# A change to a kernel

A Trainium2 kernel in Tile for eight cores. Each change is traced through the code before it is run; then its result is given, and at the end why.

## The inputs

From the reference program:

~~~python
D_MODEL = 1024
BATCH = 1
SEQ = 2048
DEPTH = 1
PLE_DIM = 256
EXPAND = 2
D_MIX = EXPAND * D_MODEL
GLA_WIDTH = D_MIX // 2
GLA_HEADS = 4
GLA_KEY_WIDTH = GLA_WIDTH // 2
GLA_HEAD_K = GLA_KEY_WIDTH // GLA_HEADS
GLA_HEAD_V = GLA_WIDTH // GLA_HEADS
GLA_GATE_RANK = 16
GLA_GATE_NORMALIZER = 16.0
GLA_CHUNK = 64
SSD_WIDTH = D_MIX - GLA_WIDTH
SSD_HEAD_DIM = 64
SSD_HEADS = SSD_WIDTH // SSD_HEAD_DIM
SSD_GROUPS = 2
SSD_HEADS_PER_GROUP = SSD_HEADS // SSD_GROUPS
SSD_STATE = 128
SSD_CONV = 4
SSD_CHUNK = 64
SSD_CONV_DIM = SSD_WIDTH + 2 * SSD_GROUPS * SSD_STATE
EPS = 1e-6
SPLIT_SIZES = (GLA_KEY_WIDTH, GLA_KEY_WIDTH, GLA_WIDTH, GLA_WIDTH, GLA_GATE_RANK, SSD_WIDTH, SSD_CONV_DIM, SSD_HEADS)
D_IN_PROJ = sum(SPLIT_SIZES)
kernel_name = 'hymba_gla_ssd_hybrid_block'
_first_inputs = setup_float32
_narrow_inputs = setup_float32
~~~

The reference program's inputs, by name, type and shape, before any split over the cores:

~~~text
x: bfloat16 [1, 2048, 1024]
p: bfloat16 [1, 1, 2048, 256]
norm_w: bfloat16 [1, 1024]
w_in: bfloat16 [1, 1024, 5664]
gla_gate_up: bfloat16 [1, 16, 512]
gla_gate_b: bfloat16 [1, 512]
gla_norm_w: bfloat16 [1, 256]
conv_w: bfloat16 [1, 4, 1536]
conv_b: bfloat16 [1, 1536]
dt_bias: bfloat16 [1, 16]
a_log: bfloat16 [1, 16]
d_skip: bfloat16 [1, 16]
ssd_norm_w: bfloat16 [1, 1024]
w_out: bfloat16 [1, 2048, 1024]
w_pe: bfloat16 [1, 256, 1024]
w_pe_gate: bfloat16 [1, 1024, 1024]
pe_norm_w: bfloat16 [1, 1024]
final_norm_w: bfloat16 [1024]
~~~

## The kernel

This version passes the check below. Parts that the changes do not touch are left out, as marked.

~~~python
import numpy as np
import ml_dtypes
import concourse.bass as bass
from concourse import mybir
from concourse.libnrt import PhysicalAddress, get_dma_mask_from_physical, logical_to_physical_core_id
from concourse.kernels.custom_comms.operand import DstId, remote_transfer
BF = mybir.dt.bfloat16
F32 = mybir.dt.float32
AF = mybir.ActivationFunctionType
OP = mybir.AluOpType
AX = ("core_a", "core_b", "hbm")
EPS = 1e-6
ALL = [list(range(8))]
def input_shard_spec():
    return {"x": (None, AX, None), "p": (None, None, AX, None)}
def _consts():
    t = np.arange(128)
    ident = np.eye(128)
    m1 = (t[:, None] > t[None, :]).astype(np.float32)
    m2 = (t[:, None] <= t[None, :]).astype(np.float32)
    lo = (t <= 63).astype(np.float32)
    m2c = m2 - lo[:, None]
    ones = np.ones((128, 128))
    ext = np.stack([np.ones(128), lo], 1)
    return np.concatenate([ident, m1, m2, m2c, ones, ext], 1).astype(ml_dtypes.bfloat16)
def _plan(parity):
    phys = [logical_to_physical_core_id(lg, parity, trn_type="TRN2") for lg in range(128)]
    out = {}
    for lg, ps in enumerate(phys):
# ... lines 30 to 42 left out
        out[ps] = (rank, peers, masks, to_root)
    return out
def kernel(tc, ins, outs):
    nc = tc.nc
    V, S, G, T, SY = nc.vector, nc.scalar, nc.gpsimd, nc.tensor, nc.sync
# ... lines 48 to 51 left out
    with ExitStack() as es:
# ... lines 53 to 57 left out
        ddp = es.enter_context(tc.tile_pool(name="ddp", bufs=1, space=bass.MemoryType.DRAM))
        pj = es.enter_context(tc.psum_pool(name="pj", bufs=4))
        pw = es.enter_context(tc.psum_pool(name="pw", bufs=2))
        def pst(shape, dt=F32):
            return pj.tile(shape, dt, name="ps", tag="pj")
        ident_t = cp.tile([128, 128], BF, name="ident")
        cst = cp.tile([128, 514], BF, name="cst")
# ... lines 65 to 67 left out
        x = cp.tile([128, 2, 1024], BF, name="x")
        win = ins["w_in"][0].rearrange("(k p) n -> p k n", p=128)
        wv = [wp.tile([128, 8, 512], BF, name="wv0", offset=2 * 8192)]
        vec = lambda n: ins[n][0].rearrange("(b p) -> b p", p=128)
        rown = cp.tile([8, 128], BF, name="rown")
# ... lines 73 to 77 left out
        for k in range(0, 8, 2):
            SY.dma_start(out=wv[0][:, k:k + 2], in_=win[:, k:k + 2, 1024:1536])
        nhalf = cp.tile([128, 4], F32, name="nhalf")
        G.memset(nhalf[:], -0.5)
        epsc = cp.tile([128, 4], F32, name="epsc")
        G.memset(epsc[:], EPS)
        wrm = cp.tile([128, 512], BF, name="wrm")
        V.memset(wrm[:], 1.0)
        rowc = cp.tile([60, 128], BF, name="rowc")
        rowm = cp.tile([18, 128], BF, name="rowm")
        gup = cp.tile([17, 512], BF, name="gup")
        warm = cp.tile([128, 4], F32, name="warm")
        dtb = cp.tile([128, 16], BF, name="dtb")
        alg = cp.tile([128, 16], BF, name="alg")
        w_sm = cp.tile([128, 8, 32], BF, name="w_sm")
        def wload(src, name, slot):
            w = wp.tile([128, 8, 512], BF, name=name, offset=slot * 8192)
            SY.dma_start(out=w[:], in_=src)
            return w
        wk = wp.tile([128, 8, 512], BF, name="wk", offset=0)
        def wk_load(hf):
            SY.dma_start(out=wk[:, :, hf * 256:(hf + 1) * 256], in_=win[:, :, 512 + hf * 256:768 + hf * 256])
        wk_load(0)
        SY.dma_start(out=w_sm[:, :, 0:16], in_=win[:, :, 3072:3088])
        SY.dma_start(out=w_sm[:, :, 16:32], in_=win[:, :, 5648:5664])
        SY.dma_start(out=gup[0:16, :], in_=ins["gla_gate_up"][0])
        SY.dma_start(out=gup[16:17, :], in_=ins["gla_gate_b"][0:1, :])
        wk_load(1)
        SY.dma_start(out=cst[:], in_=cst_d[:, 128:642])
        SY.dma_start(out=dtb[:], in_=ins["dt_bias"][0:1, :].partition_broadcast(128))
        SY.dma_start(out=alg[:], in_=ins["a_log"][0:1, :].partition_broadcast(128))
        SY.dma_start(out=rowc[0:48, :], in_=ins["conv_w"][0].rearrange("j (b p) -> (j b) p", p=128))
        SY.dma_start(out=rowc[48:60, :], in_=vec("conv_b"))
        wx = [None] * 3
        def xload(i):
            wx[i] = wload(win[:, :, 4112 + i * 512:4112 + (i + 1) * 512], f"wx{i}", (4, 5, 1)[i])
        xload(0)
        wv.append(wload(win[:, :, 1536:2048], "wv1", 3))
        dsk = cp.tile([128, 16], BF, name="dsk")
        SY.dma_start(out=dsk[:], in_=ins["d_skip"][0:1, :].partition_broadcast(128))
        SY.dma_start(out=rowm[0:8, :], in_=vec("pe_norm_w"))
        SY.dma_start(out=rowm[8:16, :], in_=vec("ssd_norm_w"))
        SY.dma_start(out=rowm[16:18, :], in_=vec("gla_norm_w"))
        swr = cp.tile([128, 1024], BF, name="swr")
        gwr = cp.tile([128, 256], BF, name="gwr")
        fnw = cp.tile([128, 1024], BF, name="fnw")
        uT = cp.tile([128, 8, 260], BF, name="uT")
        pows = {}
        def rstd(ss, n, w, tag):
            rs = tq.tile([128, w], F32, name="rs" + tag, tag=f"rs{w}")
            G.tensor_tensor(ss[0:n, 0:w], ss[0:n, 0:w], epsc[0:n, 0:w], op=OP.add)
            pows[tag] = G.tensor_tensor(rs[0:n, :], ss[0:n, 0:w], nhalf[0:n, 0:w], op=OP.pow)
            return rs
        def sumsq(srcs, n, width, tag):
            ss = tq.tile([128, 4], F32, name="ss" + tag, tag="ss", bufs=4)
            for i, s_ in enumerate(srcs):
                junk = tp.tile([128, 1024], BF, name="junk", tag="jk", bufs=2)
                S.activation(junk[0:n, 0:s_.shape[-1]], s_, AF.Square, scale=width ** -0.5, accum_out=ss[0:n, i:i + 1])
            return ss
        coln = cp.tile([128, 8], F32, name="coln")
        colc = cp.tile([128, 60], F32, name="colc")
        colm = cp.tile([128, 18], F32, name="colm")
        nw, pnw, sw, gw = coln[:], colm[:, 0:8], colm[:, 8:16], colm[:, 16:18]
        def columns(rows, n, *dsts):
            pc = pst([128, 1024], BF)
            T.transpose(pc[:, 0:n], rows[:], ident[0:n, 0:n])
            for d, lo, hi in dsts:
                op = V.tensor_copy(d[:], pc[:, lo:hi])
            return op
        order = tc.manual_schedule(engines={mybir.EngineType.Activation, mybir.EngineType.DVE, mybir.EngineType.Pool,
                                            mybir.EngineType.PE})
        order.__enter__()
        uh = cp.tile([3, 1024], BF, name="uh")
        zero = cp.tile([3, 1024], BF, name="zero")
# ... lines 152 to 154 left out
        gl = cp.tile([17, 256], BF, name="gl")
        G.memset(gl[:], 1.0)
        an = cp.tile([128, 16], F32, name="an")
        S.activation(warm[:], nhalf[:], AF.Softplus)
        wps = pw.tile([128, 1024], F32, name="psw", tag="pw")
        def warm_up(n):
            for _ in range(n):
                T.matmul(wps[:, 0:512], wrm[:, 0:128], wrm[:], start=True, stop=True)
        xTn = wp.tile([128, 8, 256], BF, name="xTn", offset=6 * 8192)
        v = cp.tile([128, 2, 1024], BF, name="v")
        rss, sss = [], []
        junks = [tp.tile([128, 1024], BF, name="junk", tag="jk", bufs=2) for c in range(2)]
        own = lambda k: uT[:, k, 4:260]
        tok = lambda k, c: uT[:, k, 4 + c * 128:132 + c * 128]
        def square(c):
            ss = tq.tile([128, 4], F32, name=f"ssx{c}", tag="ss", bufs=4)
            n = (512, 1024)[c]
            S.activation(junks[c][:, 0:n], x[:, c, 0:n], AF.Square, scale=1.0 / 32, accum_out=ss[:, 0:1])
            if c == 0:
                V.scalar_tensor_tensor(junks[c][:, 512:1024], x[:, c, 512:1024], 1.0 / 1024, x[:, c, 512:1024],
                                       op0=OP.mult, op1=OP.mult, accum_out=ss[:, 1:2])
            sss.append(ss)
        def mean(c):
            ss = sss[c]
            if c == 0:
                V.tensor_scalar(ss[:, 1:2], ss[:, 1:2], ss[:, 0:1], EPS, op0=OP.add, op1=OP.add)
            else:
                V.tensor_scalar(ss[:, 1:2], ss[:, 0:1], EPS, None, op0=OP.add)
            rs = tq.tile([128, 1], F32, name=f"rsx{c}", tag="rs1")
            G.tensor_tensor(rs[:], ss[:, 1:2], nhalf[:, 0:1], op=OP.pow)
            rss.append(rs)
        def x_turn(c):
            pss_ = []
            for lo, hi in ((0, 5), (5, 8)):
                ps = pst([128, hi - lo, 128], BF)
                for k in range(lo, hi):
                    T.transpose(ps[:, k - lo, :], x[:, c, k * 128:(k + 1) * 128], ident)
                pss_.append(ps)
            return pss_
        def x_evac(c, pss_):
            ts = slice(c * 128, c * 128 + 128)
            V.tensor_tensor(xTn[:, 0:5, ts], pss_[0][:], nw[:, 0:5].unsqueeze(2).to_broadcast([128, 5, 128]), op=OP.mult)
            for k in range(5, 8):
                S.activation(xTn[:, k, ts], pss_[1][:, k - 5, :], AF.Copy, scale=nw[:, k:k + 1])
        vps = {}
        def vfirst(c, *ks):
            if c not in vps:
                vps[c] = pst([128, 512])
            for k in ks:
                T.matmul(vps[c][:], xTn[:, k, c * 128:c * 128 + 128], wv[0][:, k, :], start=(k == 0), stop=(k == 7))
            if ks[-1] == 7:
                S.activation(v[:, c, 0:512], vps[c][:], AF.Copy, scale=rss[c][:])
        dgs, rps = {}, {}
        def r_diag(c):
            dg = dgs[c] = tp.tile([128, 2, 128], BF, name=f"dg{c}", tag="gt", bufs=4)
            V.tensor_scalar(dg[:, 0], ident, rss[c][:], None, op0=OP.mult)
            V.scalar_tensor_tensor(dg[:, 1], ident, rss[c][:], dg[:, 0], op0=OP.mult, op1=OP.subtract)
        def r_spread(c):
            rps[c] = pst([128, 128])[:] if c else wps[:, 512:640]
            for i in range(2):
                T.matmul(rps[c], wrm[:, 0:128], dgs[c][:, i], start=(i == 0), stop=(i == 1))
        def u_of(c, lo):
            V.tensor_tensor(uT[:, lo:lo + 4, 4 + c * 128:132 + c * 128], xTn[:, lo:lo + 4, c * 128:c * 128 + 128],
                            rps[c].unsqueeze(1).to_broadcast([128, 4, 128]), op=OP.mult)
# ... lines 219 to 243 left out
        uedge = tp.tile([128, 1024], BF, name="uedge", tag="t2")
# ... lines 245 to 254 left out
        ec.wait_inc(ec.sems[0], 2, acquire=[uh[:]], expected_ns=2500)
        edge.__exit__(None, None, None)
        seg = [wp.tile([128, 2, 16, 64], F32, name=f"seg{c}", offset=(7 + c) * 8192) for c in range(2)]
        for c in range(2):
            G.memset(seg[c][64:128, 0], 0.0)
        cbias = lambda b: colc[:, 48 + b:49 + b]
        kmm = [None] * 8
        def kproj(n):
            for _ in range(n):
                h, k = divmod(len(kmm), 8)
                kmm.append(T.matmul(kps[:, h // 2, h % 2, :], wk[:, k, h * 128:(h + 1) * 128], own(k), start=(k == 0), stop=(k == 7)))
        kps = pw.tile([128, 1024], F32, name="psw", tag="pw")[:].rearrange("p (a h t) -> p a h t", a=2, h=2)
        psm = pw.tile([128, 1024], F32, name="psw", tag="pw")[:, 0:64].rearrange("p (c h) -> p c h", c=2)
# ... lines 268 to 273 left out
        glt = cp.tile([128, 2, 16], BF, name="glt")
        V.tensor_copy(glt[:], psm[:, :, 0:16])
        dv = cp.tile([128, 2, 16], F32, name="dv")
        dt = cp.tile([128, 2, 16], F32, name="dt")
        abf = cp.tile([128, 2, 16], BF, name="abf")
        la = cp.tile([128, 2, 512], BF, name="la")
# ... lines 280 to 293 left out
        V.scalar_tensor_tensor(abf[:], dt[:], -1.0, an[:].unsqueeze(1).to_broadcast([128, 2, 16]),
                               op0=OP.mult, op1=OP.mult)
        order.__exit__(None, None, None)
        early = tc.manual_schedule(engines={mybir.EngineType.PE, mybir.EngineType.SP})
        early.__enter__()
        columns(rowc, 60, (colc, 0, 60))
        kproj(8)
        ee = cp.tile([128, 2, 4, 256], BF, name="ee", tag="ee")
        eq, ek = ee[:, 0], ee[:, 1]
        gx = cp.tile([128, 2, 4, 2], F32, name="gx")
        psx = pst([128, 2, 4, 2])
        for c in range(2):
            for h in range(4):
                T.matmul(psx[:, c, h, :], la[:, c, h * 128:(h + 1) * 128], ext, start=True, stop=True)
        V.tensor_scalar(gx[:], psx[:], -1.0 / 16, None, op0=OP.mult)
        psc = pw.tile([128, 1024], F32, name="psw", tag="pw")
        for c in range(2):
# ... lines 311 to 315 left out
        g_lm = cp.tile([128, 2, 4], F32, name="g_lm")
        g_el = cp.tile([128, 2, 4], F32, name="g_el")
        g_em = cp.tile([128, 2, 4], F32, name="g_em")
        g_c1 = cp.tile([128, 4], F32, name="g_c1")
        V.tensor_tensor(g_lm[:], gx[:, :, :, 0], gx[:, :, :, 1], op=OP.subtract)
        S.activation(g_lm[:], g_lm[:], AF.Exp)
        S.activation(g_el[:], gx[:, :, :, 0], AF.Exp)
        S.activation(g_em[:], gx[:, :, :, 1], AF.Exp)
        V.tensor_tensor(g_c1[:], g_el[:, 0, :], g_em[:, 1, :], op=OP.mult)
        kproj(8)
        ps = pst([128, 8, 4], BF)
        for k in range(8):
            T.transpose(ps[:, k, 0:3], uh[0:3, k * 128:(k + 1) * 128], ident[0:3, 0:3])
        V.tensor_tensor(uT[:, :, 1:4], ps[:, :, 0:3], nw.unsqueeze(2).to_broadcast([128, 8, 3]), op=OP.mult)
        pct = pst([128, 256])
        for c in range(2):
            T.matmul(pct[0:16, c * 128:(c + 1) * 128], abf[:, c, :], m2, start=True, stop=True)
        xload(2)
        cumt = cp.tile([16, 256], F32, name="cumt")
        V.tensor_copy(cumt[:], pct[0:16, :])
        cum_d = ddp.tile([2, 2, 1024], F32, name="cum_d")
        SY.dma_start(out=cum_d[:].rearrange("c f (h i) -> h c f i", h=16), in_=cumt[:].rearrange("h (c f i) -> h c f i", c=2, f=2))
        def seg_load(c):
            SY.dma_start(out=seg[c][0:64].rearrange("p f h i -> p (f h i)"),
                         in_=cum_d[c:c + 1].rearrange("c f n -> c (f n)").partition_broadcast(64))
            SY.dma_start(out=seg[c][64:128, 1].rearrange("p h i -> p (h i)"), in_=cum_d[c, 1:2, :].partition_broadcast(64))
        xload(1)
        seg_load(0)
        pid = SY.partition_id()
        psd = pst([128, 112])
        T.matmul(psd[:, 96:112], ones, abf[:, 0, :], start=True, stop=False)
        T.matmul(psd[:, 96:112], ones, abf[:, 1, :], start=False, stop=True)
        T.matmul(psd[:, 0:16], m1, abf[:, 0, :], start=True, stop=True)
        T.matmul(psd[:, 16:32], ones, abf[:, 1, :], start=True, stop=True)
        T.matmul(psd[:, 32:48], m1, abf[:, 1, :], start=True, stop=True)
        T.matmul(psd[:, 48:64], m2, abf[:, 0, :], start=True, stop=True)
        T.matmul(psd[:, 64:80], m2, abf[:, 1, :], start=True, stop=True)
        T.matmul(psd[:, 80:96], ones, abf[:, 0, :], start=True, stop=True)
        wd = cp.tile([128, 7, 16], F32, name="wd")
        wd_exp = S.activation(wd[:], psd[:].rearrange("p (a h) -> p a h", a=7), AF.Exp)
        tc.add_manual_dep(S.activation(warm[:, 1:2], nhalf[:, 0:1], AF.Silu).ins, wd_exp.ins.name, mybir.DependencyInfo(
            mybir.DependencyClass.Sync, mybir.DependencyReason.DATA), reason="order")
        ncj = cp.tile([128, 2, 16], F32, name="ncj")
        V.tensor_scalar(ncj[:], psd[:, 48:80].rearrange("p (c h) -> p c h", c=2), -1.0, None, op0=OP.mult)
        ecum = lambda c: wd[:, 3 + c, :]
        ecl = wd[:, 5, :]
        V.tensor_tensor(wd[:, 0, :], wd[:, 0, :], dt[:, 0, :], op=OP.mult)
        V.tensor_tensor(wd[:, 2, :], wd[:, 2, :], dt[:, 1, :], op=OP.mult)
        kd = cp.tile([128, 4, 256], BF, name="kd")
        for hp in range(2):
            V.tensor_tensor(kd[:, hp * 2:hp * 2 + 2, :], kps[:, hp], ek[:, hp * 2:hp * 2 + 2, :], op=OP.mult)
        W = cp.tile([128, 2, 2, 8, 128], BF, name="W", tag="W")
        def after(op, *others):
            for other in others:
                tc.add_manual_dep(op.ins, other.ins.name, mybir.DependencyInfo(
                    mybir.DependencyClass.Sync, mybir.DependencyReason.DATA), reason="order")
            return op
        def seg_diff(c, g):
            part = seg[c][:, :, g * 8:g * 8 + 8, :]
            G.tensor_tensor(part, part, ncj[:, c, g * 8:g * 8 + 8].unsqueeze(1).unsqueeze(3).to_broadcast([128, 2, 8, 64]), op=OP.add)
        def seg_min(c, g):
            part = seg[c][:, :, g * 8:g * 8 + 8, :]
            return V.tensor_scalar(part, part, 0.0, None, op0=OP.min)
        def seg_exp(c, g):
            return S.activation(W[:, c, g].rearrange("p h (f i) -> p f h i", f=2), seg[c][:, :, g * 8:g * 8 + 8, :], AF.Exp)
        xb = cp.tile([128, 12, 256], BF, name="xb", tag="Q")
        def xbc(b):
            ps = pst([128, 512])
            for k in range(8):
                T.matmul(ps[:, 0:259], wx[b // 4][:, k, (b % 4) * 128:(b % 4 + 1) * 128], uT[:, k, 1:260],
                         start=(k == 0), stop=(k == 7))
            acc = dp.tile([128, 256], F32, name="acc", tag="acc")
            first = S.activation(acc[:], ps[:, 0:256], AF.Identity, scale=colc[:, b:b + 1], bias=cbias(b))
            for j in range(1, 4):
                op = V.scalar_tensor_tensor(xb[:, b, :] if j == 3 else acc[:], ps[:, j:256 + j],
                                            colc[:, j * 12 + b:j * 12 + b + 1], acc[:], op0=OP.mult, op1=OP.add)
            return first, op
        ksc = cp.tile([128, 2, 4, 128], BF, name="ksc", tag="S")
        kt = cp.tile([128, 2, 4, 128], BF, name="kt")
        def ktok(i):
            c = i
            G.tensor_tensor(ksc[:, i], kd[:, :, c * 128:(c + 1) * 128], g_lm[:, c, :].unsqueeze(2).to_broadcast([128, 4, 128]),
                            op=OP.mult)
            SY.dma_start_transpose(out=kt[:, i], in_=ksc[:, i].rearrange("p h t -> p (h t)"))
        def vproj(c, q):
            ps, fs = pst([128, 512]), slice(512 + q * 256, 768 + q * 256)
            for k in range(8):
                T.matmul(ps[:, 0:256], tok(k, c), wv[1][:, k, q * 256:q * 256 + 256], start=(k == 0), stop=(k == 7))
            return S.copy(v[:, c, fs], ps[:, 0:256])
        xs = cp.tile([128, 8, 2, 128], BF, name="xs")
        btok = cp.tile([128, 2, 2, 128], BF, name="btok")
        bct = cp.tile([128, 4, 256], BF, name="bct")
        cbm = cp.tile([128, 2, 2, 128], BF, name="cbm")
        cb_last = []
        def cb_mm():
            cb = pst([128, 512])
            ps = cb[:].rearrange("p (c g i) -> p c g i", c=2, g=2)
            for c in range(2):
                for g in range(2):
                    cb_last[:] = [T.matmul(ps[:, c, g, :], bct[:, g, c * 128:(c + 1) * 128],
                                           bct[:, 2 + g, c * 128:(c + 1) * 128], start=True, stop=True)]
            return cb
        def cb_scores(cb):
            op = V.tensor_tensor(cbm[:].rearrange("p c g i -> p (c g) i"), cb[:].rearrange("p (a i) -> p a i", a=4),
                            m2.unsqueeze(1).to_broadcast([128, 4, 128]), op=OP.mult)
            return op
        def w_mult(c):
            for g in range(2):
                last = V.tensor_tensor(W[:, c, g], W[:, c, g], cbm[:, c, g, :].unsqueeze(1).to_broadcast([128, 8, 128]),
                                       op=OP.mult)
            return last
        def xs_tok(hf):
            SY.dma_start_transpose(out=xs[:, hf * 4:hf * 4 + 4].rearrange("p b c q -> p (b c) q"),
                                   in_=xb[:, hf * 4:hf * 4 + 4, :].rearrange("p b t -> p (b t)"))
        for g in range(2):
            seg_diff(0, g)
        for b in range(3):
            xbc(b)
        vproj(0, 0)
        ktok(0)
        ktok(1)
        xbc(3)
        xq, _ = xbc(8)
        after(S.activation(xb[:, 0:4, :], xb[:, 0:4, :], AF.Silu), xq)
        xs_tok(0)
        seg_load(1)
        wq = wp.tile([128, 8, 512], BF, name="wq", offset=6 * 8192)
        SY.dma_start(out=wq[:, :, 0:256], in_=win[:, :, 0:256])
        xbc(9)
        vproj(0, 1)
        xbc(4)
        xbc(5)
        xq, _ = xbc(6)
        after(S.activation(bct[:, 0:2], xb[:, 8:10, :], AF.Silu), xq)
        SY.dma_start_transpose(out=btok[:].rearrange("p g c n -> p (g c) n"), in_=bct[:, 0:2, :].rearrange("p g t -> p (g t)"))
        SY.dma_start(out=wq[:, :, 256:512], in_=win[:, :, 256:512])
        wg = [wp.tile([128, 8, 512], BF, name="wg0", offset=0)]
        SY.dma_start(out=wg[0][:, 0:2], in_=win[:, 0:2, 2048:2560])
        xbc(7)
        vproj(1, 0)
        xq, _ = xbc(10)
        after(S.activation(xb[:, 4:8, :], xb[:, 4:8, :], AF.Silu), xq)
        vproj(1, 1)
        acc, conv = xbc(11)
        early.__exit__(None, None, None)
        early = tc.manual_schedule(engines={mybir.EngineType.PE, mybir.EngineType.SP, mybir.EngineType.DVE,
                                            mybir.EngineType.Activation})
        early.__enter__()
        xs_tok(1)
        SY.dma_start(out=wg[0][:, 2:8], in_=win[:, 2:8, 2048:2560])
        wg.append(wload(win[:, :, 2560:3072], "wg1", 1))
        SY.dma_start(out=gwr[:], in_=ins["gla_norm_w"][0:1, :].partition_broadcast(128))
        wz = [wp.tile([128, 8, 512], BF, name=f"wz{i}", offset=(4 + i) * 8192) for i in range(2)]
        after(columns(rowm, 18, (colm, 0, 18)), conv)
        st32 = cp.tile([128, 8, 131], F32, name="st", tag="S")
        st, dec = st32[:].bitcast(BF), st32[:, :, 128:131]
        g_dec = cp.tile([128, 4], F32, name="g_dec")
        V.tensor_tensor(g_dec[:], g_el[:, 0, :], g_el[:, 1, :], op=OP.mult)
        for i in range(2):
            V.tensor_copy(dec[:, i::2, 0], g_dec[:])
        V.tensor_copy(dec[:, :, 1:3], wd[:, 6, :].rearrange("p (r s) -> p r s", s=2))
        xr = lambda c: xs[:, :, c, :].rearrange("p b (s q) -> p b s q", s=2)
        pair = lambda a: a.rearrange("p (b s q) -> p b s q", s=2, q=64)
        perh = lambda a: a.rearrange("p (b s) -> p b s", s=2).unsqueeze(3).to_broadcast([128, a.shape[-1] // 2, 2, 64])
        bc16 = lambda a: a.unsqueeze(2).to_broadcast([128, 16, 64])
        sdec = wp.tile([128, 1024], F32, name="sdec", offset=2 * 8192)
        xe = cp.tile([128, 3, 1024], BF, name="xe", tag="R")
        def xe_of(e, i, hf):
            hs = slice(hf * 8, hf * 8 + 8)
            return e.tensor_tensor(pair(xe[:, i, hf * 512:(hf + 1) * 512]), xr(i // 2)[:, hf * 4:hf * 4 + 4], perh(wd[:, i, hs]),
                                   op=OP.mult)
        xe_of(G, 0, 0)
        xe_of(G, 2, 0)
        for g in range(2):
            seg_diff(1, g)
        seg_min(0, 0)
        hv = lambda a: a.rearrange("p (r q) -> p r q", r=2)
        s0m = cp.tile([128, 4, 256], BF, name="s0m")
        s0s = cp.tile([128, 1024], BF, name="s0s")
        pss = {}
        def ssd_state(c, g):
            gs = slice(g * 512, (g + 1) * 512)
            ps = pss[c, g] = p1[:, c * 512:c * 512 + 512] if g else pst([128, 512])[:]
            T.matmul(ps, btok[:, g, c, :], xe[:, 2 * c, gs], start=True, stop=True)
        def state_dec(e, g):
            gs, hs = slice(g * 512, (g + 1) * 512), slice(g * 8, g * 8 + 8)
            op = e.tensor_tensor(sdec[:, gs].rearrange("p (h q) -> p h q", h=8), pss[0, g].rearrange("p (h q) -> p h q", h=8),
                                 wd[:, 1, hs].unsqueeze(2).to_broadcast([128, 8, 64]), op=OP.mult)
            return op
        def state_sum(g):
            return V.tensor_tensor(st[:, g * 4:g * 4 + 4, 128:256], pss[1, g].rearrange("p (r q) -> p r q", r=4),
                            sdec[:, g * 512:(g + 1) * 512].rearrange("p (r q) -> p r q", r=4), op=OP.add)
        p0, p1 = (pw.tile([128, 1024], F32, name="psw", tag="pw") for _ in range(2))
        loc = cp.tile([128, 1024], F32, name="loc")
        qps = []
        qmm = []
        def qproj(n):
            for _ in range(n):
                h, k = divmod(len(qmm), 8)
                if k == 0 and h % 2 == 0:
                    qps.append(pst([128, 2, 256]))
                qmm.append(T.matmul(qps[-1][:, h % 2, :], wq[:, k, h * 128:(h + 1) * 128], own(k), start=(k == 0), stop=(k == 7)))
        for h in range(4):
            hs = slice(h * 256, (h + 1) * 256)
            if h == 2:
                qproj(4)
# ... lines 522 to 525 left out
        ssd_state(1, 0)
        locs = [S.copy(loc[:, ls], p1[:, ls]) for ls in (slice(0, 512), slice(512, 1024))]
        after(locs[0], acc)
        def st_gla(h):
            hs = slice(h * 256, (h + 1) * 256)
            return V.scalar_tensor_tensor(st[:, 2 * h:2 * h + 2, 0:128], hv(p0[:, hs]), g_el[:, 1, h:h + 1], hv(loc[:, hs]),
                                          op0=OP.mult, op1=OP.add)
        for h in range(4):
            s0m_ = S.activation(s0m[:, h, :], p0[:, h * 256:(h + 1) * 256], AF.Copy, scale=g_em[:, 1, h:h + 1])
        xe_of(G, 0, 1)
        xe_of(G, 2, 1)
        for h in range(4):
            op = st_gla(h)
        after(SY.dma_start(out=wz[0][:, 0:4], in_=win[:, 0:4, 3088:3600]), op)
        S.copy(s0s[:, 0:512], pss[0, 0])
        S.activation(bct[:, 2:4], xb[:, 10:12, :], AF.Silu)
        state_dec(V, 0)
        state_sum(0)
        seg_min(0, 1)
        qproj(18)
        ssd_state(0, 1)
        ssd_state(1, 1)
        s0s1 = S.copy(s0s[:, 512:1024], pss[0, 1])
        cbs = cb_mm()
        state_dec(V, 1)
        last = state_sum(1)
        early.__exit__(None, None, None)
        late = tc.manual_schedule(engines={mybir.EngineType.PE, mybir.EngineType.DVE, mybir.EngineType.SP, mybir.EngineType.Pool})
        late.__enter__()
        for g in range(2):
            behind = after(seg_min(1, g), last)
        cb_scores(cbs)
        qd = cp.tile([128, 4, 256], BF, name="qd")
        wo_d = ins["w_out"][0].rearrange("(a k p) n -> a p k n", a=2, p=128)
        wo0 = wp.tile([128, 8, 512], BF, name="wo00", offset=7 * 8192)
        after(SY.dma_start(out=wz[0][:, 4:8], in_=win[:, 4:8, 3088:3600]), behind)
        SY.dma_start(out=wz[1][:], in_=win[:, :, 3600:4112])
        SY.dma_start(out=swr[:], in_=ins["ssd_norm_w"][0:1, :].partition_broadcast(128))
        wo = [[wo0], []]
        def qdec(hp):
            V.scalar_tensor_tensor(qd[:, hp * 2:hp * 2 + 2, :], qps[hp][:], 128.0 ** -0.5, eq[:, hp * 2:hp * 2 + 2, :],
                                   op0=OP.mult, op1=OP.mult)
        qdec(0)
        qdec(1)
        segs = [after(seg_exp(c, g), s0m_, s0s1) for c in range(2) for g in range(2)]
        rc32 = cp.tile([128, 8, 131], F32, name="rc", tag="Q")
        rc = rc32[:].bitcast(BF)
        pre = cp.tile([128, 8, 256], BF, name="pre", tag="P")
        pin_s = cp.tile([128, 8, 256], BF, name="pin_s")
        G.memset(pre[:, 0, :], 0.0)
        sc = cp.tile([128, 2, 4, 128], BF, name="sc")
        G.memset(sc[64:128, :, :, 0:64], 0.0)
        xch = tc.collective(replica_groups=ALL, shared_outs=[rc32[:], pin_s[:]], sems=2)
        xc = xch.__enter__()
        def alltoall(sem, dst, src):
            for arm in tc.SwitchCoreId([mybir.EngineType.Pool], n=256):
                rank, peers, masks, _ = plans[arm.node_id_4 & 1][arm.pa.phys]
                moves = []
                for r in range(8):
                    to = PhysicalAddress.from_phys(peers[r])
                    moves.append(remote_transfer(
                        dst_ids=[DstId(rid=to.rid, pnc=to.pnc)], dma_engine_mask=masks[r],
                        remote_sem=sem.sem, src=src[:, r, :], dst=dst[:, rank, :]))
                xc.remote_dma_fused(moves)
            xc.wait_inc(sem, 16, acquire=[dst[:]], expected_ns=2500)
        alltoall(xc.sems[0], rc32, st32)
        sz = cp.tile([128, 2, 1024], BF, name="sz")
        sg = cp.tile([128, 2, 1024], BF, name="sg")
        def zg(c, a, hf):
            dst, ws = ((sg, wg), (sz, wz))[a]
            fs = slice(hf * 512, (hf + 1) * 512)
            ps = pst([128, 512])
            for k in range(8):
                T.matmul(ps[:], tok(k, c), ws[hf][:, k, :], start=(k == 0), stop=(k == 7))
            S.activation(dst[:, c, fs], ps[:], AF.Silu)
        def zg_wide(c, a, prev=None):
            dst, ws = ((sg, wg), (sz, wz))[a]
            ps = pw.tile([128, 1024], F32, name="psw", tag="pw")
            for hf in range(2):
                for k in range(8):
                    mm = T.matmul(ps[:, hf * 512:(hf + 1) * 512], tok(k, c), ws[hf][:, k, :], start=(k == 0), stop=(k == 7))
                    if prev and hf == k == 0:
                        after(mm, prev)
            return S.activation(dst[:, c, :], ps[:], AF.Silu)
        def gate_norm(c):
            sgc = sg[:, c, :].rearrange("p (h q) -> p h q", h=4)
            G.tensor_tensor(sgc, sgc, gwr[:].unsqueeze(1).to_broadcast([128, 4, 256]), op=OP.mult)
        xdt = cp.tile([128, 2, 1024], BF, name="xdt")
        def xdt_of(c):
            return G.tensor_tensor(pair(xdt[:, c, :]), xr(c), perh(dt[:, c, :]), op=OP.mult)
        def xsd_of(c):
            G.tensor_tensor(xr(c), xr(c), perh(dsk[:]), op=OP.mult)
        after(xdt_of(0), behind)
        xsd_of(0)
        after(zg_wide(0, 0, qmm[-1]), *segs)
        gate_norm(0)
        rdec = rc32[:, :, 128:131]
        V.tensor_copy(pre[:, 1, :], rc[:, 0, 0:256])
        for m in range(2, 8):
            for lo, hi, d in ((0, 128, 0), (128, 192, 1), (192, 256, 2)):
                last = V.scalar_tensor_tensor(pre[:, m, lo:hi], pre[:, m - 1, lo:hi], rdec[:, m - 1, d:d + 1],
                                              rc[:, m - 1, lo:hi], op0=OP.mult, op1=OP.add)
        alltoall(xc.sems[1], pin_s, pre)
        xch.__exit__(None, None, None)
        wpg_d = ins["w_pe_gate"][0].rearrange("(k p) n -> p k n", p=128)
        wo1 = wp.tile([128, 8, 512], BF, name="wo01", offset=2 * 8192)
        wo2 = wp.tile([128, 8, 512], BF, name="wo11", offset=3 * 8192)
        wo3 = wp.tile([128, 8, 512], BF, name="wo10", offset=8 * 8192)
        wpg = [wp.tile([128, 8, 512], BF, name="wpg0", offset=6 * 8192), None]
        wpe = cp.tile([128, 2, 1024], BF, name="wpe", tag="ee")
        def late_load(w, src, ks=slice(None)):
            load = SY.dma_start(out=w[:, ks], in_=src[:, ks])
            tc.add_manual_dep(load.ins, last.ins.name, mybir.DependencyInfo(
                mybir.DependencyClass.Sync, mybir.DependencyReason.DATA), reason="weights behind the exchange")
        late_load(wo0, wo_d[0][:, :, 0:512])
        wo[0].append(wo3)
        wo[1] = [wo1, wo2]
        w_mult(0)
        def scores(c):
            ps = pst([128, 4, 128])
            for h in range(4):
                T.matmul(ps[:, h, :], kd[:, h, c * 128:(c + 1) * 128], qd[:, h, c * 128:(c + 1) * 128],
                         start=True, stop=True)
            V.tensor_tensor(sc[:, c, :, 64:128], ps[:, :, 64:128],
                            m2[:, 64:128].unsqueeze(1).to_broadcast([128, 4, 64]), op=OP.mult)
            V.tensor_tensor(sc[0:64, c, :, 0:64], ps[0:64, :, 0:64],
                            m2[0:64, 0:64].unsqueeze(1).to_broadcast([64, 4, 64]), op=OP.mult)
        xdt_of(1)
        zg_wide(1, 0)
        gate_norm(1)
        scores(0)
        scores(1)
        zg_wide(0, 1)
        sig = cp.tile([128, 2, 1024], BF, name="sig", tag="P")
        sis1 = cp.tile([128, 1024], BF, name="sis1")
        for h in range(4):
            sig_ = V.tensor_scalar(hv(sig[:, 0, h * 256:(h + 1) * 256]), pin_s[:, 2 * h:2 * h + 2, 0:128], g_em[:, 0, h:h + 1],
                            None, op0=OP.mult)
        w_mult(1)
        pT = cp.tile([128, 2, 256], BF, name="pT")
        after(SY.dma_start_transpose(out=pT[:], in_=ins["p"][0, 0]), sig_)
        late_load(wpe, ins["w_pe"][0].rearrange("(k p) n -> p k n", p=128))
        late_load(wo1, wo_d[0][:, :, 512:1024], slice(0, 4))
        for h in range(4):
            hs = slice(h * 256, (h + 1) * 256)
            V.scalar_tensor_tensor(hv(sig[:, 1, hs]), pin_s[:, 2 * h:2 * h + 2, 0:128], g_c1[:, h:h + 1],
                                   hv(s0m[:, h, :]), op0=OP.mult, op1=OP.add)
        late.__exit__(None, None, None)
        late = tc.manual_schedule(engines={mybir.EngineType.PE, mybir.EngineType.SP, mybir.EngineType.Pool})
        late.__enter__()
        pe = cp.tile([128, 2, 1024], BF, name="pe", tag="R")
        mx = cp.tile([128, 16, 256], BF, name="mx", tag="Q")
        ogs, yns, pys, pos = [None, None], [None, None], [None, None], [None, None]
        def gla_out(c):
            cs = slice(c * 128, (c + 1) * 128)
            po = pw.tile([128, 1024], F32, name="psw", tag="pw")
            for h in range(4):
                hs = slice(h * 256, (h + 1) * 256)
                T.matmul(po[:, hs], sc[:, c, h, :], v[:, c, hs], start=True, stop=False)
                T.matmul(po[:, hs], qd[:, h, cs], sig[:, c, hs], start=False, stop=True)
            pos[c] = po, rstd(sumsq([po[:, h * 256:(h + 1) * 256] for h in range(4)], 128, 256, f"o{c}"), 128, 4, f"o{c}")
        def gla_fin(c):
            po, rs = pos[c]
            og = ogs[c] = tp.tile([128, 1024], BF, name="og", tag="t2")
            for h in range(4):
                hs = slice(h * 256, (h + 1) * 256)
                V.scalar_tensor_tensor(og[:, hs], po[:, hs], rs[:, h:h + 1], sg[:, c, hs], op0=OP.mult, op1=OP.mult)
        def ssd_in(c):
            py = pys[c] = pw.tile([128, 1024], F32, name="psw", tag="pw")
            for h in range(16):
                T.matmul(py[:, h * 64:(h + 1) * 64], W[:, c, h // 8, h % 8, :], xdt[:, c, h * 64:(h + 1) * 64],
                         start=True, stop=True)
        def ssd_out(c):
            cs = slice(c * 128, (c + 1) * 128)
            yn = yns[c] = tp.tile([128, 1024], BF, name="yn", tag="t2")
            for g in range(2):
                gs = slice(g * 512, (g + 1) * 512)
                pi = pst([128, 512])
                T.matmul(pi[:], bct[:, 2 + g, cs], sis1[:, gs] if c else pin_s[:, g * 4:g * 4 + 4, 128:256],
                         start=True, stop=True)
                V.tensor_tensor(yn[:, gs].rearrange("p (h q) -> p h q", h=8), pi[:].rearrange("p (h q) -> p h q", h=8),
                                ecum(c)[:, g * 8:(g + 1) * 8].unsqueeze(2).to_broadcast([128, 8, 64]), op=OP.mult)
                yb = yn[:, gs].rearrange("p (b q) -> p b q", q=128)
                V.tensor_tensor(yb, yb, xs[:, g * 4:g * 4 + 4, c, :], op=OP.add)
        def ssd_fin(c):
            py, yn = pys[c], yns[c]
            for g in range(2):
                gs = slice(g * 512, (g + 1) * 512)
                op = V.tensor_tensor(yn[:, gs], py[:, gs], yn[:, gs], op=OP.add)
                if g:
                    after(op, prev)
                prev = V.tensor_tensor(yn[:, gs], yn[:, gs], sz[:, c, gs], op=OP.mult)
            rs = rstd(sumsq([yn[:, g * 512:(g + 1) * 512] for g in range(2)], 128, 512, f"y{c}"), 128, 2, f"y{c}")
            for g in range(2):
                gs = slice(g * 512, (g + 1) * 512)
                V.scalar_tensor_tensor(yn[:, gs], yn[:, gs], rs[:, g:g + 1], swr[:, gs], op0=OP.mult, op1=OP.mult)
        def mixT(a, c):
            cs = slice(c * 128, (c + 1) * 128)
            src = (ogs, yns)[a][c]
            SY.dma_start_transpose(out=mx[:, a * 8:a * 8 + 8, cs], in_=src[:])
        def pe_proj(c):
            for hf in range(2):
                ps = pst([128, 512])
                for k in range(2):
                    T.matmul(ps[:], pT[:, k, c * 128:(c + 1) * 128], wpe[:, k, hf * 512:(hf + 1) * 512],
                             start=(k == 0), stop=(k == 1))
                S.activation(pe[:, c, hf * 512:(hf + 1) * 512], ps[:], AF.Copy, scale=0.5)
        hbs = [tp.tile([128, 1024], BF, name=f"hb{c}", tag="t2") for c in range(2)]
        hTs = [tp.tile([128, 8, 128], BF, name=f"hT{c}", tag="t2") for c in range(2)]
        rhs_, hss, hjk = [None, None], [None, None], [None, None]
        ops = {}
        def oproj(c, hf, a):
            cs, fs = slice(c * 128, (c + 1) * 128), slice(hf * 512, (hf + 1) * 512)
            if a == 0:
                ops[c, hf] = pst([128, 512])
            ps = ops[c, hf]
            for k in range(8):
                T.matmul(ps[:], mx[:, a * 8 + k, cs], wo[hf][a][:, k, :], start=(a == 0 and k == 0),
                         stop=(a == 1 and k == 7))
            if a:
                V.tensor_tensor(hbs[c][:, fs], ps[:], x[:, c, fs], op=OP.add)
        def hT_of(c, hf):
            hb, hT = hbs[c], hTs[c]
            if not hf:
                hss[c] = tq.tile([128, 4], F32, name=f"ssh{c}", tag="ss", bufs=4)
                hjk[c] = tp.tile([128, 1024], BF, name="junk", tag="jk", bufs=2)
# ... lines 752 to 757 left out
            if hf:
                ss = hss[c]
                S.activation(hjk[c][:, 512:1024], hb[:, 512:1024], AF.Square, scale=1.0 / 32, accum_out=ss[:, 1:2])
                rs = tq.tile([128, 1], F32, name=f"rsh{c}", tag="rs1")
                V.tensor_scalar(ss[:, 1:2], ss[:, 1:2], ss[:, 0:1], EPS, op0=OP.add, op1=OP.add)
                G.tensor_tensor(rs[:], ss[:, 1:2], nhalf[:, 0:1], op=OP.pow)
                rhs_[c] = tq.tile([128, 1], F32, name="rh", tag="rh")
                V.tensor_scalar(rhs_[c][:], rs[:], 0.5, None, op0=OP.mult)
                V.tensor_tensor(hb[:], hb[:], pe[:, c, :], op=OP.add)
        fin = [wp.tile([128, 8, 1024], BF, name=f"fin{c}", offset=(0, 4)[c] * 8192) for c in range(2)]
# ... lines 768 to 790 left out
        fss = [tq.tile([128, 8], F32, name=f"fss{c}", tag="fss") for c in range(2)]
        mines = [tp.tile([128, 1024], BF, name=f"mine{c}", tag="t2") for c in range(2)]
        def gates(c, parts):
            hb, hT, rh, mine, fss_ = hbs[c], hTs[c], rhs_[c], mines[c], fss[c]
            gts = []
            junk = tp.tile([128, 1024], BF, name="junk", tag="jk", bufs=2)
            def square(i):
                lo, hi = parts[i]
                S.activation(junk[:, lo:hi], hb[:, lo:hi], AF.Square, scale=1.0 / 32, accum_out=fss_[:, i:i + 1])
            for i, (lo, hi) in enumerate(parts):
                if i == 3:
                    yield
                n, fs = hi - lo, slice(lo, hi)
                if i == 0:
                    ps_ = [pst([128, 512]), pst([128, 512])]
# ... lines 806 to 813 left out
                gt = tp.tile([128, 512], BF, name="gt", tag="gt", bufs=4)
# ... lines 815 to 822 left out
            V.tensor_scalar(fss_[:, 4:5], fss_[:, 0:1], fss_[:, 1:2], EPS, op0=OP.add, op1=OP.add)
            V.scalar_tensor_tensor(junk[:, lo:hi], hb[:, lo:hi], 1.0 / 1024, hb[:, lo:hi], op0=OP.mult, op1=OP.mult,
                                   accum_out=fss_[:, 3:4])
            V.tensor_scalar(fss_[:, 5:6], fss_[:, 3:4], fss_[:, 2:3], fss_[:, 4:5], op0=OP.add, op1=OP.add)
            rs = tq.tile([128, 1], F32, name=f"rsf{c}", tag="rs1")
            G.tensor_tensor(rs[:], fss_[:, 5:6], nhalf[:, 0:1], op=OP.pow)
            for lo, hi in parts[2:]:
                V.tensor_tensor(mine[:, lo:hi], hb[:, lo:hi], fnw[:, lo:hi], op=OP.mult)
            for q in range(4):
                qs = slice(q * 256, q * 256 + 256)
                V.tensor_scalar(mine[:, qs], mine[:, qs], rs[:], None, op0=OP.mult)
            send(c, mine)
        gla_out(0)
        G.tensor_tensor(sis1[:].rearrange("p (h q) -> p h q", h=16),
                        pin_s[:, :, 128:256].rearrange("p r (s q) -> p r s q", s=2),
                        ecl.rearrange("p (r s) -> p r s", s=2).unsqueeze(3).to_broadcast([128, 8, 2, 64]), op=OP.mult)
        G.tensor_tensor(sis1[:], sis1[:], s0s[:], op=OP.add)
        ssd_out(0)
        ssd_in(0)
        gla_fin(0)
        mixT(0, 0)
        late_load(wo1, wo_d[0][:, :, 512:1024], slice(4, 8))
        late_load(wo3, wo_d[1][:, :, 0:512])
        ssd_fin(0)
        xsd_of(1)
        mixT(1, 0)
        late_load(wo2, wo_d[1][:, :, 512:1024], slice(0, 4))
        late_load(wo2, wo_d[1][:, :, 512:1024], slice(4, 8))
        zg(1, 1, 0)
        zg(1, 1, 1)
        gla_out(1)
        ssd_in(1)
        pe_proj(0)
        oproj(0, 0, 0)
        ssd_out(1)
        gla_fin(1)
        mixT(0, 1)
        late_load(wpg[0], wpg_d[:, :, 0:512])
        wpg[1] = cp.tile([128, 8, 512], BF, name="wpg1", tag="W")
        SY.dma_start(out=wpg[1][:], in_=wpg_d[:, :, 512:1024])
        ssd_fin(1)
        mixT(1, 1)
        SY.dma_start(out=fnw[:], in_=ins["final_norm_w"].rearrange("(a n) -> a n", a=1).partition_broadcast(128))
        oproj(0, 1, 0)
        oproj(0, 0, 1)
        oproj(0, 1, 1)
        hT_of(0, 0)
        oproj(1, 0, 0)
        hT_of(0, 1)
        oproj(1, 1, 0)
        late.__exit__(None, None, None)
        gather = tc.collective(replica_groups=ALL, shared_outs=[fin[0][:], fin[1][:]], sems=10)
        cc = gather.__enter__()
# ... lines 876 to 883 left out
        hT_of(1, 1)
        late.__exit__(None, None, None)
        last_ = tc.manual_schedule(engines={mybir.EngineType.PE, mybir.EngineType.Activation, mybir.EngineType.DVE})
        last_.__enter__()
        list(gates(1, [(0, 256), (256, 512), (512, 896), (896, 1024)]))
        last_.__exit__(None, None, None)
        gather.__exit__(None, None, None)
~~~

## The check

Each version is built for the chip and then run in the instruction-level simulator with its race detector on. The run must end, and the outputs must be finite and agree with the reference within bounds. A version can fail by a data race, a semaphore race, a deadlock, NaN or inf, wrong values, a read of memory that it has not written, or a refusal by the build. The simulator fills memory that was never written with NaN and refuses most reads of bytes that still belong to an earlier tile. Tile gives a tile its slot at its first write; tiles of one tag take their slots in the order in which the code first writes them, while other ready work may be reordered; a deadlock over slots is found when the kernel is built.

## Change 1, to the kernel above

~~~diff
--- before.py
+++ after.py
@@ -340,7 +340,6 @@
                          in_=cum_d[c:c + 1].rearrange("c f n -> c (f n)").partition_broadcast(64))
             SY.dma_start(out=seg[c][64:128, 1].rearrange("p h i -> p (h i)"), in_=cum_d[c, 1:2, :].partition_broadcast(64))
         xload(1)
-        seg_load(0)
         pid = SY.partition_id()
         psd = pst([128, 112])
         T.matmul(psd[:, 96:112], ones, abf[:, 0, :], start=True, stop=False)
@@ -373,9 +372,9 @@
         def seg_diff(c, g):
             part = seg[c][:, :, g * 8:g * 8 + 8, :]
             G.tensor_tensor(part, part, ncj[:, c, g * 8:g * 8 + 8].unsqueeze(1).unsqueeze(3).to_broadcast([128, 2, 8, 64]), op=OP.add)
-        def seg_min(c, g):
+        def seg_min(c, g, e=V):
             part = seg[c][:, :, g * 8:g * 8 + 8, :]
-            return V.tensor_scalar(part, part, 0.0, None, op0=OP.min)
+            return e.tensor_scalar(part, part, 0.0, None, op0=OP.min)
         def seg_exp(c, g):
             return S.activation(W[:, c, g].rearrange("p h (f i) -> p f h i", f=2), seg[c][:, :, g * 8:g * 8 + 8, :], AF.Exp)
         xb = cp.tile([128, 12, 256], BF, name="xb", tag="Q")
@@ -427,13 +426,14 @@
         def xs_tok(hf):
             SY.dma_start_transpose(out=xs[:, hf * 4:hf * 4 + 4].rearrange("p b c q -> p (b c) q"),
                                    in_=xb[:, hf * 4:hf * 4 + 4, :].rearrange("p b t -> p (b t)"))
-        for g in range(2):
-            seg_diff(0, g)
         for b in range(3):
             xbc(b)
         vproj(0, 0)
         ktok(0)
         ktok(1)
+        seg_load(0)
+        for g in range(2):
+            seg_diff(0, g)
         xbc(3)
         xq, _ = xbc(8)
         after(S.activation(xb[:, 0:4, :], xb[:, 0:4, :], AF.Silu), xq)
@@ -450,7 +450,7 @@
         SY.dma_start_transpose(out=btok[:].rearrange("p g c n -> p (g c) n"), in_=bct[:, 0:2, :].rearrange("p g t -> p (g t)"))
         SY.dma_start(out=wq[:, :, 256:512], in_=win[:, :, 256:512])
         wg = [wp.tile([128, 8, 512], BF, name="wg0", offset=0)]
-        SY.dma_start(out=wg[0][:, 0:2], in_=win[:, 0:2, 2048:2560])
+        SY.dma_start(out=wg[0][:, 0:3], in_=win[:, 0:3, 2048:2560])
         xbc(7)
         vproj(1, 0)
         xq, _ = xbc(10)
@@ -462,7 +462,7 @@
                                             mybir.EngineType.Activation})
         early.__enter__()
         xs_tok(1)
-        SY.dma_start(out=wg[0][:, 2:8], in_=win[:, 2:8, 2048:2560])
+        SY.dma_start(out=wg[0][:, 3:8], in_=win[:, 3:8, 2048:2560])
         wg.append(wload(win[:, :, 2560:3072], "wg1", 1))
         SY.dma_start(out=gwr[:], in_=ins["gla_norm_w"][0:1, :].partition_broadcast(128))
         wz = [wp.tile([128, 8, 512], BF, name=f"wz{i}", offset=(4 + i) * 8192) for i in range(2)]
@@ -553,8 +553,8 @@
         late = tc.manual_schedule(engines={mybir.EngineType.PE, mybir.EngineType.DVE, mybir.EngineType.SP, mybir.EngineType.Pool})
         late.__enter__()
         for g in range(2):
-            behind = after(seg_min(1, g), last)
-        cb_scores(cbs)
+            seg_min(1, g, G)
+        behind = after(cb_scores(cbs), last)
         qd = cp.tile([128, 4, 256], BF, name="qd")
         wo_d = ins["w_out"][0].rearrange("(a k p) n -> a p k n", a=2, p=128)
         wo0 = wp.tile([128, 8, 512], BF, name="wo00", offset=7 * 8192)
@@ -568,6 +568,7 @@
         qdec(0)
         qdec(1)
         segs = [after(seg_exp(c, g), s0m_, s0s1) for c in range(2) for g in range(2)]
+        w_mult(0)
         rc32 = cp.tile([128, 8, 131], F32, name="rc", tag="Q")
         rc = rc32[:].bitcast(BF)
         pre = cp.tile([128, 8, 256], BF, name="pre", tag="P")
@@ -640,7 +641,6 @@
         late_load(wo0, wo_d[0][:, :, 0:512])
         wo[0].append(wo3)
         wo[1] = [wo1, wo2]
-        w_mult(0)
         def scores(c):
             ps = pst([128, 4, 128])
             for h in range(4):
@@ -655,13 +655,13 @@
         gate_norm(1)
         scores(0)
         scores(1)
+        w_mult(1)
         zg_wide(0, 1)
         sig = cp.tile([128, 2, 1024], BF, name="sig", tag="P")
         sis1 = cp.tile([128, 1024], BF, name="sis1")
         for h in range(4):
             sig_ = V.tensor_scalar(hv(sig[:, 0, h * 256:(h + 1) * 256]), pin_s[:, 2 * h:2 * h + 2, 0:128], g_em[:, 0, h:h + 1],
                             None, op0=OP.mult)
-        w_mult(1)
         pT = cp.tile([128, 2, 256], BF, name="pT")
         after(SY.dma_start_transpose(out=pT[:], in_=ins["p"][0, 0]), sig_)
         late_load(wpe, ins["w_pe"][0].rearrange("(k p) n -> p k n", p=128))
@@ -842,10 +842,11 @@
         gla_fin(0)
         mixT(0, 0)
         late_load(wo1, wo_d[0][:, :, 512:1024], slice(4, 8))
-        late_load(wo3, wo_d[1][:, :, 0:512])
+        late_load(wo3, wo_d[1][:, :, 0:512], slice(0, 4))
         ssd_fin(0)
         xsd_of(1)
         mixT(1, 0)
+        late_load(wo3, wo_d[1][:, :, 0:512], slice(4, 8))
         late_load(wo2, wo_d[1][:, :, 512:1024], slice(0, 4))
         late_load(wo2, wo_d[1][:, :, 512:1024], slice(4, 8))
         zg(1, 1, 0)
~~~

### Trace

1. Hunks in order.
 - `seg_load(0)` leaves its place after `xload(1)`: SP queue, tiles `cum_d` and `seg[0]`.
 - `seg_min` gains an engine argument `e=V`.
 - The `seg_diff(0, g)` loop moves from before the first `xbc` to after `ktok(1)`, with `seg_load(0)` just ahead of it.
 - The `wg[0]` load splits at k=3 instead of k=2 (two hunks).
 - `seg_min(1, g)` moves to Pool, and `behind` becomes the `cb_scores` instruction, after `last`.
 - `w_mult(0)` moves ahead of the exchange; `w_mult(1)` moves ahead of `zg_wide(0, 1)`. Both touch `W` and `cbm`.
 - The `wo3` load splits in two around `mixT(1, 0)`.

2. Moved `seg_load(0)`. Writers of `seg[0]`: `G.memset(seg[c][64:128, 0], 0.0)` covers partitions 64-127, f=0. `seg_load(0)` writes partitions 0-63 for f=0,1 and 64-127 for f=1. The two together cover all 128×2×16×64. Its source `cum_d` is filled by `SY.dma_start(out=cum_d[:]...` earlier in the same code. The Trainium skill's DMA page says that two DMAs on one queue are not ordered for read-after-write, so a completion wait is needed. The pair remains a write and then a read of one tracked DRAM tile, and Tile places its wait from that access history. The move puts more work between them and removes no tracked access.

3. Does `seg_diff(0, g)` still follow the load in code? The new text is `ktok(0)`, `ktok(1)`, `seg_load(0)`, then `seg_diff(0, 0)` and `seg_diff(0, 1)`. The load comes first, so the dependency runs load to add. Had only the load moved, the add would have read NaN; both moved. `ncj` is written by `V.tensor_scalar(ncj[:], psd[:, 48:80]...` well before. Closed.

4. Can SP and Pool wait on each other? In this region the manual engines are PE and SP. SP order is now: `xload(1)`, transpose `kt[:,0]`, transpose `kt[:,1]`, the two `seg_load(0)` DMAs, `xs_tok(0)`, `seg_load(1)`. The transposes need `ksc`, which Pool makes from `kd` and `g_lm`; neither needs `seg`. The dependency chain is `ktok` → transpose → `seg_load(0)` → `seg_diff(0)`, with no edge back. If Pool stayed with `seg_diff` ahead of `ktok`, a cycle would form, but the code order has `ktok` first and Pool is free here, so a ready `ktok` can be placed. `xs_tok(0)` needs the Silu on `xb[:, 0:4]`, which depends on `xbc` 0-3 and, through `after`, on `xbc(8)`; none of these need `seg`. No cycle.

5. `wg[0]` split. First part `[:, 0:3]`, second `[:, 3:8]`: 3+5=8 blocks, with the same ranges on the source `win[:, 0:3, ...]` and `win[:, 3:8, ...]`. The slot at offset 0 belonged to `wk`, whose last readers are the `kproj(8)` matmuls, ahead in PE order. The first write remains the claim of the slot. Complete and disjoint.

6. `seg_min(1, g, G)`. The operand is `seg[1][:, :, g*8:g*8+8, :]`, fp32 in SBUF, partition plus three dims of 2, 8 and 64; `seg_diff` already gives Pool the same pattern in place. No PSUM is involved, so Pool's ban on PSUM is not met. `min` with 0.0 is an elementwise scalar op in fp32, so the values match what Vector would give. The Pool page of the Trainium skill warns that consecutive Pool instructions are no barrier across cores, but each core handles its own 16 partitions and both ops use the same 128 partitions, so `seg_diff(1, g)` followed by `seg_min(1, g)` stays within a core; Tile tracks the pair besides.

7. Does anything still depend on `seg_min(1, g)` finishing? `seg_exp(1, g)` reads the same bytes, so the read-after-write edge now runs Pool to Activation. Pool is manual in `late`: `seg_min(1,0)`, `seg_min(1,1)`, the memset of `pre[:, 0, :]`, the memset of `sc`, then the exchange sends. The mins need only `seg_diff(1, g)`, thus `seg_load(1)`, which was issued in the first `early` region. They do not wait on anything after themselves.

8. New `behind`. `cb_scores` has `return op`, so `after(cb_scores(cbs), last)` receives an instruction; `last` here is `state_sum(1)`, on the same Vector queue and earlier in its order. Users are the `wz[0][:, 4:8]` load and `xdt_of(0)`. `cb_scores` needs `cb_mm`, which PE issues before `early` exits. No user lies upstream of it. The old `behind` also implied `seg_min(1, 1)` done; does either user need that? `wz[0]` sits at slot 4 and `xdt` has its own tile, so neither shares bytes with `seg`.

9. `w_mult(0)` earlier. Vector's order becomes `cb_scores`, `qdec(0)`, `qdec(1)`, `w_mult(0)`, then `V.tensor_copy(pre[:, 1, :], rc...)`. It reads `W[:, 0, g]` from `seg_exp(0, g)`, issued one line above in code, and `cbm` from `cb_scores`. `seg_exp(0, g)` needs `seg_min(0, 0)` and `seg_min(0, 1)`, which are Vector work of the previous region, plus `s0m_` and `s0s1`, Activation copies of finished PSUM. Does any of that wait on Vector work behind `w_mult(0)`? No: `s0s1` reads `pss[0, 1]`, produced by `ssd_state(0, 1)` from `xe` and `btok`. `qdec` frees the `qps` banks before the stall, so PE's later `pst` calls are not held by `w_mult(0)`.

10. Could the stall hold the exchange? The first `alltoall` sends `st32`, all of whose writers precede. Pool does not wait for `w_mult(0)` there. `xdt_of(0)` on Pool waits only for `cb_scores`. Only the scan is delayed, which is timing.

11. `w_mult(1)` after `scores(1)`. It reads `W[:, 1]` from `seg_exp(1, g)`, and `zg_wide(0, 0)` is already made to follow all four exps. Its consumer `ssd_in(1)` comes much later. The multiplication occurs once for each c: one call `w_mult(0)` and one `w_mult(1)` remain, each old call being removed, so nothing is masked twice. `wpg1`, which takes tag `W`, is written after `ssd_in(1)`.

12. `wo3` halves: `slice(0, 4)` and `slice(4, 8)`. Slot 8 was held by `seg[1]`, whose last reader is `seg_exp(1, 1)`, long past. Between the halves SP issues `mixT(1, 0)`, which needs `ssd_fin(0)`, thus `ssd_in(0)` and `ssd_out(0)`; none reads `wo3`. Its first reader is `oproj(0, 0, 1)`, after both halves in code. Covered.

13. Slot 7: `wo0` is written by `late_load(wo0, ...)` after `seg_exp(0, g)` in code, while `seg[0]` keeps the same last readers. Moving the load of `seg[0]` later does not extend beyond that point.

14. Forecast: no fault found. The riskiest new access is the later load and add on `seg[0]`, closed by `seg_load(0)` standing directly above the `seg_diff(0, g)` loop and behind `ktok`, which needs no `seg`. Next is Pool's `min` on `seg[1]`, closed by its dependence only on `seg_diff(1, g)`. The remaining doubt is how the builder treats the new Pool operation and the left-out lines.

Verdict before the run: it passes the check (chance of passing: 87 in 100).

### Result

The version passed the check.

## Why change 1 passed

A near version read memory that it had not written, or went out of bounds:

~~~text
concourse.bass_interp.WorkerFailure: Worker process crashed during simulation: 1 (exit code 1), 4 (exit code 1), 5 (exit code 1), 6 (exit code 1), 7 (exit code 1), 8 (exit code 1)
Worker 1 raised RuntimeError: Attempt to read data for sbuf tensor seg0_531 (id: 47) accessed memory that's partially uninitialized
(The other workers' errors are in this exception's `raised`, and on stderr.)
~~~

From that version to this one:

~~~diff
--- before.py
+++ after.py
@@ -427,6 +427,4 @@
             SY.dma_start_transpose(out=xs[:, hf * 4:hf * 4 + 4].rearrange("p b c q -> p (b c) q"),
                                    in_=xb[:, hf * 4:hf * 4 + 4, :].rearrange("p b t -> p (b t)"))
-        for g in range(2):
-            seg_diff(0, g)
         for b in range(3):
             xbc(b)
@@ -435,4 +433,6 @@
         ktok(1)
         seg_load(0)
+        for g in range(2):
+            seg_diff(0, g)
         xbc(3)
         xq, _ = xbc(8)
~~~

The move could most easily break at `seg[0]`. `seg_diff(0, g)` adds in place over all 128 partitions and both f halves. Only `G.memset(seg[c][64:128, 0], 0.0)` and the two DMAs of `seg_load(0)` fill those bytes: the memset gives partitions 64-127 at f=0, and the DMAs give partitions 0-63 and partitions 64-127 at f=1.

Tile takes dependencies from the access history as the code is traced, so a read written above its writer gets no edge to it. In the passing version `seg_load(0)` stands directly above `for g in range(2): seg_diff(0, g)`, so the adds wait for the DMAs.

The near version had the same later `seg_load(0)`, but left the loop before `for b in range(3)`. At that point only the memset had written the tile. Its run stopped with "Attempt to read data for sbuf tensor seg0_531" and "partially uninitialized", and "partially" fits the memset quarter. The message names the tensor but not the instruction; `seg_diff(0, 0)` is the likely reader. The two versions differ only in where that loop stands. The deciding rule comes from the code order and the message.

On a chip. No chip run of this version is shown, and a pass in the simulator leaves that open.

The trace in hindsight. The forecast was right. Step 3 decided it, and it even named the near version: "Had only the load moved, the add would have read NaN". The bytes were unwritten, but the simulator refused the read outright as uninitialized memory.

Step 4's "If Pool stayed with `seg_diff` ahead of `ktok`, a cycle would form" holds for the order of Pool's queue while the adds depend on the load, but not for the code order: with the adds traced before the load there is no edge from load to add, and the near run ended in an uninitialized read, not a deadlock. Step 10's "waits only for `cb_scores`" leaves out that `xdt_of(0)` also reads `xs` and `dt`; nothing rests on it.

The result settles the doubts about the Pool `min` for build and simulator, and the SP and Pool ordering. Step 14 left the omitted lines open without resting on them.

To carry over. When a load into a tile is moved later in Tile code, check that every read of those bytes, in-place updates included, still stands below it; a partial memset does not cover the rest.
